# A change to a kernel

A Trainium2 kernel in raw Bass. Each change is traced through the code before it is run; then its result is given, and at the end why.

## The inputs

From the reference program:

~~~python
D_MODEL = 2048
BATCH = 1
SEQ = 256
DEPTH = 2
N_EVEN = (DEPTH + 1) // 2
N_ODD = DEPTH // 2
EPS = 1e-6
ROPE_BASE = 10000.0
S5_WIDTH = 512
S5_GROUP = 16
S5_GROUPS = S5_WIDTH // S5_GROUP
S5_STATE = 64
RET_HEADS = 6
RET_HEAD_DIM = 256
RET_WIDTH = RET_HEADS * RET_HEAD_DIM
RET_CHUNK = 128
EVEN_IN = S5_WIDTH + 4 * RET_WIDTH
MLA_HEADS = 16
MLA_NOPE = 128
MLA_ROPE = 64
MLA_V = 128
MLA_Q_RANK = 512
MLA_KV_RANK = 512
MLA_DOWN = MLA_Q_RANK + MLA_KV_RANK + MLA_ROPE
ATTN_BLOCK = 128
D_FF = 5632
CONV_WIDTH = 3
kernel_name = "hybrid_s5_retention_mla_convffn"
~~~

The reference program's inputs, by name, type and shape:

~~~text
x: float32 [1, 256, 2048]
ln_mix_even: float32 [1, 2048]
w_in_even: float32 [1, 2048, 6656]
s5_lambda_re: float32 [1, 32, 64]
s5_lambda_im: float32 [1, 32, 64]
s5_log_dt: float32 [1, 32]
s5_b_re: float32 [1, 32, 64, 16]
s5_b_im: float32 [1, 32, 64, 16]
s5_c_re: float32 [1, 32, 16, 64]
s5_c_im: float32 [1, 32, 16, 64]
s5_d: float32 [1, 512]
s5_glu_w: float32 [1, 512, 512]
s5_glu_b: float32 [1, 512]
ret_norm: float32 [1, 1536]
w_out_even: float32 [1, 2048, 2048]
ln_mix_odd: float32 [1, 2048]
mla_w_down: float32 [1, 2048, 1088]
mla_q_norm: float32 [1, 512]
mla_w_uq: float32 [1, 512, 3072]
mla_kv_norm: float32 [1, 512]
mla_w_ukv: float32 [1, 512, 4096]
w_out_odd: float32 [1, 2048, 2048]
ln_ffn: float32 [2, 2048]
ffn_w_up: float32 [2, 2048, 11264]
ffn_conv_w: float32 [2, 3, 11264]
ffn_conv_b: float32 [2, 11264]
ffn_w_down: float32 [2, 5632, 2048]
ln_final: float32 [2048]
~~~

## The kernel

This version passes the check below. Parts that the changes do not touch are left out, as marked.

~~~python
import math
from contextlib import ExitStack
import numpy as np
import concourse.bass as bass
from concourse import mybir
P = 128
T = 256
D = 2048
KD = D // P
S5W, S5G, S5H, S5P = 512, 32, 16, 64
RH, RD = 6, 256
MH, MN, MR, MV = 16, 128, 64, 128
# ... lines 13 to 16 left out
GS = FS // 2
GK = 2 * GS
# ... lines 19 to 21 left out
SLOTS = 4
# ... lines 23 to 38 left out
def at(c, s=0, r=None):
    return c if r is None else r * s + c
def build(nc, A, out):
# ... lines 42 to 46 left out
    with ctx:
        def sb(name, shape, dt=fp32, c=ctx):
            return c.enter_context(nc.sbuf_tensor(name, shape, dt))
        def sem(name):
            return ctx.enter_context(nc.semaphore(name))
# ... lines 52 to 54 left out
        raw = sb("raw", [P, SLOTS, 2048])
        hi = sb("hi", [P, SLOTS, 1024], f32r)
        lo = sb("lo", [P, SLOTS, 1024], f32r)
# ... lines 58 to 82 left out
        S = sb("S", [P, 3, 2, 2, T], fp32, even)
# ... lines 84 to 118 left out
        KN = sb("KN", [P, 2, T], fp32, odd)
        QX = sb("QX", [P, T], fp32, odd)
        QRp = sb("QRp", [P, T], fp32, odd)
        KX = sb("KX", [P, T], fp32, odd)
        KRz = sb("KRz", [P, 2, T], fp32, odd)
        rt = sb("rt", [P, 2, T], fp32, odd)
        st8 = sb("st8", [P, 2, 6], fp32, odd)
        rc = sb("rc", [P, T], fp32, odd)
        cn = sb("cn", [P, 2, 2, T], fp32, odd)
        odd.close()
        Cf = C8[:, :, :].rearrange("p k t -> p (k t)")
        V2 = Cf[:, 0:4 * P].rearrange("p (h n) -> p h n", h=2)
        Sc = Cf[:, 4 * P:10 * P].rearrange("p (h n) -> p h n", h=2)
        PT = Cf[:, 10 * P:16 * P].rearrange("p (h n) -> p h n", h=2)
        ffn = ExitStack()
        YF = sb("YF", [P, GK, 2 * T], f32r, ffn)
        apad = sb("apad", [P, 2, 2, T + 2], fp32, ffn)
        cvo = sb("cvo", [P, 2, 2, T], fp32, ffn)
        sg = sb("sg", [P, 2, T], fp32, ffn)
        hid = sb("hid", [P, 2, T], fp32, ffn)
        cw = sb("cw", [P, FS, 16], fp32, ffn)
# ... lines 140 to 145 stand in the diff
        PS = ctx.enter_context(nc.psum_tensor("PS", [P, 8, 512], fp32))
        raw_full = [sem(f"raw_full{i}") for i in range(SLOTS)]
        raw_first = sem("raw_first")
        hi_ready = sem("hi_ready")
        lo_ready = sem("lo_ready")
        piece_done = sem("piece_done")
        bank_free = sem("bank_free")
        x_in = [sem(f"x_in{i}") for i in range(4)]
        small_in = sem("small_in")
        ones_set = sem("ones_set")
        sq_ready = sem("sq_ready")
        sq_added = sem("sq_added")
        ssq_ready = sem("ssq_ready")
        sum_done = sem("sum_done")
        last_sq = sem("last_sq")
        fin_pool = sem("fin_pool")
        var_ready = sem("var_ready")
        sd_ready = sem("sd_ready")
        rn_ready = sem("rn_ready")
        rt_done = sem("rt_done")
        rt_ready = sem("rt_ready")
# ... lines 167 to 170 left out
        pair = lambda e: 2 * ((e + (e >= OO_E0)) % 2)
        @block.sync
        def _(sp):
            def load(u, s, r, src, n):
                if u >= SLOTS:
                    sp.wait_ge(lo_ready, at(2 * (u - SLOTS) + 2, 2 * s, r))
                sp.dma_start(raw[:, u % SLOTS, 0:n], src).then_inc(raw_full[u % SLOTS], 16)
# ... lines 178 to 244 left out
        near_ready = sem("near_ready")
        prod_ready = sem("prod_ready")
        comb_done = sem("comb_done")
        cneg_ready = sem("cneg_ready")
        bu_done = sem("bu_done")
        bu_copied = sem("bu_copied")
        w_ready = sem("w_ready")
        z_ready = sem("z_ready")
        c_done = sem("c_done")
        y5_ready = sem("y5_ready")
        ge_ready = sem("ge_ready")
        gluw_in = sem("gluw_in")
        glu_done = sem("glu_done")
        glu_sig = sem("glu_sig")
        glu_mul = sem("glu_mul")
        glu_hi = sem("glu_hi")
        glu_lo = sem("glu_lo")
        conv_in = sem("conv_in")
        cws_ready = sem("cws_ready")
        cv_ready = sem("cv_ready")
        vc_ready = sem("vc_ready")
        silu_ready = sem("silu_ready")
# ... lines 267 to 272 stand in the diff
        cvar_ready = sem("cvar_ready")
        csd_ready = sem("csd_ready")
        ct_ready = sem("ct_ready")
        ch_ready = sem("ch_ready")
        cl_ready = sem("cl_ready")
        sw_done = sem("sw_done")
        kb_free = sem("kb_free")
        v2_ready = sem("v2_ready")
        kr_ready = sem("kr_ready")
        qx_ready = sem("qx_ready")
        qr_ready = sem("qr_ready")
        sc_done = sem("sc_done")
        sc_read = sem("sc_read")
        mx_ready = sem("mx_ready")
        ex_ready = sem("ex_ready")
        pn_ready = sem("pn_ready")
        pt_done = sem("pt_done")
        pt_ready = sem("pt_ready")
        at_done = sem("at_done")
        ah_ready = sem("ah_ready")
        al_ready = sem("al_ready")
        qn_ready = sem("qn_ready")
# ... lines 295 to 299 left out
        def _(act):
            def split(p, s, r, kind="std"):
# ... lines 302 to 305 left out
                else:
                    act.wait_ge(raw_full[u % SLOTS], at(16 * (u // SLOTS + 1), 2 * s, r))
                if p >= SLOTS:
                    act.wait_ge(piece_done, at(p - SLOTS + 1, s, r))
                act.activation(hi[:, p % SLOTS, 0:n], raw[:, u % SLOTS, off:off + n], ACT.Copy).then_inc(hi_ready, 1)
# ... lines 311 to 319 left out
            def round_x(n, j, s=0, r=None):
                act.wait_ge(xt_ready, at(8 * n + j + 1, s, r))
                x = XS[:, 2 * j:2 * j + 2, :] if r is None else XS[:, ds(r * (2 * s) + 2 * j, 2), :]
                act.activation(x[:, :, 0:T], txn[:, j % 2, :, :], ACT.Copy).then_inc(xh_ready, 1)
# ... lines 324 to 348 left out
            act.activation(rtok[:, :], PS[:, 7, T:T + 2], ACT.Copy).then_inc(rt_ready, 1)
            def even_head(r, h0, s5, glu=False):
# ... lines 351 to 360 left out
                def stage():
                    if h0 == 1:
                        act.wait_ge(bank_free, 2)
# ... lines 364 to 366 left out
                    act.activation(Bst[:, :, :], BT[:, 0, :, :] if r is None else
                                   BT[:, ds(r + (h0 - 1), 1), :, :].rearrange("p a b c -> p (a b) c"), ACT.Copy)
                    act.activation(Ust[:, :], U[:, 0, :] if r is None else
                                   U[:, ds(r + (h0 - 1), 1), :].rearrange("p a t -> p (a t)"), ACT.Copy).then_inc(staged, 1)
                def phasor_products(b, k, j):
# ... lines 372 to 376 left out
                    for m in range(2):
                        blk = slice(m0 + m, m0 + m + 1) if r is None else ds(r * 4 + (m0 + m), 1)
                        x = (E32[:, :, blk, :].rearrange("p a b n -> p a (b n)") if j == 0 else E[:, k, :, m, 0:n])
                        for ri, g in enumerate((g1, g2)):
                            ins = act.activation(g[:, :, m, 0:n], x, ACT.Copy, scale=ph[:, 5 + j, ri, blk])
# ... lines 382 to 410 left out
                act.wait_ge(piece_done, at(p0 + 12, 16, r))
                act.wait_ge(bank_free, at(e0 + 2, 4, r))
                act.activation(Vr[:, 0, :], PS[:, pair(e0 + 2), 0:T], ACT.Copy, scale=rtok[:, 0:1])
                act.activation(Vr[:, 1, :], PS[:, pair(e0 + 2) + 1, 0:T], ACT.Copy, scale=rtok[:, 1:2]).then_inc(bank_free, 1)
                if h0 == 0:
                    act.wait_ge(bt_psum, 8)
                    for b in range(2):
                        act.activation(BT[:, 2 * b:2 * b + 2, :, :].rearrange("p a b c -> p (a b c)"),
                                       PS[:, 6 + b, :], ACT.Copy).then_inc(bt_ready, 1)
# ... lines 420 to 426 left out
                for i in range(4):
# ... lines 428 to 434 left out
                    if glu and i == 1:
                        act.wait_ge(glu_mul, 1)
                        act.activation(Y5[:, :, 0:T], sigs, ACT.Copy).then_inc(glu_hi, 1)
            def root_and_gate(r, g):
                act.wait_ge(ovar_ready, at(g + 1, 1, r))
                act.activation(nwt[:, 1, :], nwt[:, 0, :], ACT.Sqrt).then_inc(osd_ready, 1)
                act.wait_ge(bank_free, at(6 + 4 * g, 4, r))
                act.activation(kq[:, :, :], Gr[:, :, :], ACT.Silu).then_inc(gs_ready, 1)
            def round_y(r, g):
                act.wait_ge(yt_ready, at(g + 1, 1, r))
                dsty = YE[:, 2 * g:2 * g + 2, 0:T] if r is None else YE[:, ds(r * 2 + 2 * g, 2), 0:T]
                act.activation(dsty, txn[:, 0, :, :], ACT.Copy).then_inc(yh_ready, 1)
            even_head(None, 0, False)
            even_head(None, 1, True)
            with act.Fori(0, 2) as r:
                even_head(r, 2, True)
            even_head(None, 4, True)
            even_head(None, 5, False, True)
            root_and_gate(None, 5)
            round_y(None, 5)
            def out_projection(n, p0):
                with act.Fori(0, 3) as r:
                    for i in range(2):
                        splits(p0 + 4 * i + 4, 8, r)
                        round_x(n, i, 2, r)
                splits(p0 + 28)
                round_x(n, 6)
                splits(p0 + 32, kinds=("std",) * 3)
                round_x(n, 7)
                split(p0 + 35, 0, None)
            def feed_forward(layer, n, p0, e0):
                for half in range(2):
# ... lines 467 to 479 stand in the diff
                            ins = act.activation(cvo[:, 1, t, :], apad[:, 1, t, 2:T + 2], ACT.Identity,
                                                 bias=cws[:, 4 * t + 11:4 * t + 12], scale=cws[:, 4 * t + 10:4 * t + 11])
                        ins.then_inc(vc_ready, 1)
                        if last:
                            split(q + 12, 0, None, "down")
                        act.wait_ge(cv_ready, at(s0 + j0 + 1, 1, r))
                        if s0 + j0:
                            act.wait_ge(hid_ready, at(s0 + j0, 1, r))
                        act.activation(sg[:, :, :], cvo[:, 0, :, :], ACT.Silu).then_inc(silu_ready, 1)
                        if last:
                            split(q + 13, 0, None, "down")
                        act.wait_ge(hid_ready, at(s0 + j0 + 1, 1, r))
                        if r is None:
                            dh = YF[:, 2 * j0:2 * j0 + 2, 0:T]
                        else:
                            dh = YF[:, ds(r * 2 + 2 * j0, 2), 0:T]
                        act.activation(dh, hid[:, :, :], ACT.Copy).then_inc(hh_ready, 1)
                    up(None, 0, ("std",) * 4, half == 0)
                    with act.Fori(0, GS - 2) as r:
                        up(r, 1, ("std",) * 4, False)
                    up(None, GS - 1, ("down",) * 4, False, True)
# ... lines 501 to 517 left out
            act.wait_ge(piece_done, F0_P0)
            act.wait_ge(bank_free, F0_E0)
            act.dma_start(cw[:, :, :], A["conv"][0, :, :, :]).then_inc(conv_in, 16)
            feed_forward(0, 1, F0_P0, F0_E0)
            act.wait_ge(piece_done, MD_P0)
            act.wait_ge(bank_free, MD_E0)
# ... lines 524 to 526 left out
            def csquare(j):
                act.wait_ge(bank_free, MD_E0 + (2 + j if j else 1))
# ... lines 529 to 535 left out
            def round_c(j):
                act.wait_ge(ct_ready, j + 1)
                act.activation(CS[:, 2 * j:2 * j + 2, 0:T], cn[:, j % 2, :, :], ACT.Copy).then_inc(ch_ready, 1)
# ... lines 539 to 565 left out
            def attended(r, c0):
                for h in range(2):
                    act.wait_ge(pt_done, at(2 * c0 + h + 1, 4, r))
                    act.activation(PT[:, h, :], PS[:, 6 + h, 0:3 * P], ACT.Copy).then_inc(pt_ready, 1)
                act.wait_ge(at_done, at(c0 + 1, 2, r))
                dy = YO[:, 2 * c0:2 * c0 + 2, 0:T] if r is None else YO[:, ds(r * 4 + 2 * c0, 2), 0:T]
                act.activation(dy, PS[:, 3, :].rearrange("p (a t) -> p a t", a=2), ACT.Copy).then_inc(ah_ready, 1)
            def keys(r, c0):
                if c0:
                    act.wait_ge(sc_done, at(2 * c0, 4, r))
                act.activation(KN[:, :, :], PS[:, 3:5, 0:T], ACT.Copy).then_inc(kb_free, 1)
            def query_rope(r, c0):
                act.wait_ge(qr_ready, at(c0 + 1, 2, r))
                act.activation(QX[:, :], PS[:, 2, 0:T], ACT.Copy).then_inc(qx_ready, 1)
            def copy_values():
                act.activation(V2[:, :, :], PS[:, 5, :].rearrange("p (a t) -> p a t", a=2),
                               ACT.Copy).then_inc(v2_ready, 1)
            def pair_body(r, c0, last=False):
                p0 = MP_P0 + 4 * c0
                splits(p0 + 2, 8, r, ("std",) * 2)
                act.wait_ge(piece_done, at(p0 + 2, 8, r))
# ... lines 587 to 589 left out
                act.wait_ge(piece_done, at(p0 + 4, 8, r))
# ... lines 591 to 593 left out
            act.wait_ge(piece_done, MP_P0 + 2)
# ... lines 595 to 598 left out
            act.wait_ge(piece_done, MP_P0 + 4)
# ... lines 600 to 610 left out
            act.wait_ge(piece_done, F1_P0)
            act.wait_ge(bank_free, F1_E0)
            act.dma_start(cw[:, :, :], A["conv"][1, :, :, :]).then_inc(conv_in, 16)
            feed_forward(1, 3, F1_P0, F1_E0)
            act.wait_ge(bank_free, F1_E0 + 2 * (2 * GS + 8))
            act.activation(lot, H[:, 14:16, :], ACT.Square).then_inc(last_sq, 1)
            act.wait_ge(var_ready, 5)
            act.activation(nwt[:, 1, 0:2], nwt[:, 0, 0:2], ACT.Sqrt).then_inc(sd_ready, 1)
            act.wait_ge(fin_norm, 2)
            act.activation(rn[:, :], PS[:, 6, 0:T], ACT.Copy).then_inc(rn_ready, 1)
            for k in range(8):
                j = (0, 5, 1, 2, 6, 3, 4, 7)[k]
                if j < FINAL_DVE:
                    act.wait_ge(fin_ready, j + 1)
                else:
                    act.wait_ge(fin_pool, j - FINAL_DVE + 1)
                act.dma_start(out[:, 2 * j:2 * j + 2, :], H[:, 2 * j:2 * j + 2, :]).then_inc(stored, 16)
            act.wait_ge(stored, 16 * 8)
        @block.vector
        def _(dve):
            V = nc.vector
            def split(p, s, r, kind="std"):
                u = p // 2
                off, n = geometry(kind, p)
                dve.wait_ge(hi_ready, at(p + 1, s, r))
                V.tensor_tensor(lo[:, p % SLOTS, 0:n], raw[:, u % SLOTS, off:off + n], f(hi[:, p % SLOTS, 0:n]),
                                ALU.subtract).then_inc(lo_ready, 1)
# ... lines 638 to 647 stand in the diff
                    for t in range(2):
                        c = VEC["g_fin"] + 2 * j0 + t
                        ht, g, k = ((H[:, 2 * j0 + t, :], vec[:, c:c + 1], XF[:, 2 * j0 + t, :]) if r is None else
                                    (H[:, ds(r * 4 + (2 * j0 + t), 1), :].rearrange("p a t -> p (a t)"),
                                     vec[:, ds(r * 4 + c, 1)],
                                     XF[:, ds(r * 4 + (2 * j0 + t), 1), :].rearrange("p a t -> p (a t)")))
                        V.tensor_scalar(k, ht, g, None, ALU.mult)
                elif n is not None:
                    dve.drain()
                    x_pair(n, j0, r)
                    x_low(n, j0, r)
            def x_pair(n, j, r=None):
                c = (VEC["g_even"], VEC["g_ffn"], VEC["g_odd"], VEC["g_ffn"] + KD)[n] + 2 * j
                for t in range(2):
                    if r is None:
                        h, g = H[:, 2 * j + t, :], vec[:, c + t:c + t + 1]
                    else:
                        h, g = H[:, ds(r * 4 + (2 * j + t), 1), :].rearrange("p a t -> p (a t)"), vec[:, ds(r * 4 + (c + t), 1)]
                    ins = V.tensor_scalar(txn[:, j % 2, t, :], h, g, None, ALU.mult)
                ins.then_inc(xt_ready, 1)
            def x_low(n, j, r=None):
                dve.wait_ge(xh_ready, at(8 * n + j + 1, 2, r))
                x = XS[:, 2 * j:2 * j + 2, :] if r is None else XS[:, ds(r * 4 + 2 * j, 2), :]
                V.tensor_tensor(x[:, :, T:2 * T], txn[:, j % 2, :, :], f(x[:, :, 0:T]), ALU.subtract).then_inc(xl_ready, 1)
            rn2 = rn[:, :].unsqueeze(1).broadcast_to([P, 2, T])
            def scale_banks(d, p_end, e, sp_=0, r=None):
# ... lines 674 to 679 stand in the diff
                newton(out_, tmp, nwt[:, 0, :], nwt[:, 1, :])
            def newton(out_, tmp, var, sd):
                V.reciprocal(out_, sd)
                dve.drain()
                V.tensor_tensor(tmp, out_, out_, ALU.mult)
                dve.drain()
                V.scalar_tensor_tensor(out=tmp, in0=tmp, scalar=-0.5, in1=var, op0=ALU.mult, op1=ALU.mult)
                dve.drain()
                V.scalar_tensor_tensor(out=out_, in0=tmp, scalar=1.5, in1=out_, op0=ALU.add, op1=ALU.mult)
                dve.drain()
            def token_norm():
                newton(nwt[:, 2, 0:2], nwt[:, 2, 2:4], nwt[:, 0, 0:2], nwt[:, 1, 0:2])
                for tt_ in range(2):
                    ins = V.tensor_scalar(rdiag[:, tt_, :], ident[:, :], nwt[:, 2, tt_:tt_ + 1], None, ALU.mult)
                ins.then_inc(diag_ready, 1)
            def root(n):
                dve.wait_ge(sum_done, n + 1)
                inv_rms(PS[:, 7, 0:T], D, var_ready, sd_ready, n + 1)
            def first_step(n, p):
                splits(p, kinds=("std",) * 2)
                root(n)
# ... lines 701 to 745 left out
            def s5_phasor():
                cs, sn, a, b, c, d_, e_, g_ = (col(i) for i in (3, 4, 5, 6, 7, 8, 9, 10))
# ... lines 748 to 758 left out
                tt(e_, sn, c, ALU.mult)
                tt(ph[:, 0, 0, :], d_, e_, ALU.subtract)
                tt(e_, sn, b, ALU.mult)
                tt(g_, cs, c, ALU.mult)
                V.tensor_tensor(ph[:, 0, 1, :], e_, g_, ALU.add).then_inc(ph_ready, 1)
# ... lines 764 to 803 left out
            scale_banks(U[:, 0:2, :], 7, 0)
            splits(8, kinds=("std",) * 2)
            scale_banks(U[:, 2:4, :], 8, 1)
# ... lines 807 to 811 left out
            def even_head(r, h0, s5, glu=False):
# ... lines 813 to 815 left out
                def rotate(d, p_end, e):
                    dve.drain()
                    dve.wait_ge(piece_done, at(p_end, 16, r))
                    b = pair(e)
                    ra, rb = txn[:, 0], txn[:, 1]
                    V.tensor_tensor(ra, PS[:, b:b + 2, 0:T], cosR[:, :].unsqueeze(1).broadcast_to([P, 2, T]), ALU.mult)
                    V.tensor_tensor(rb, PS[:, b:b + 2, 0:T], sinR[:, :].unsqueeze(1).broadcast_to([P, 2, T]),
                                    ALU.mult).then_inc(bank_free, 1)
# ... lines 824 to 893 left out
            def gate_and_variance(r, g):
                scale_banks(Gr[:, :, :], 24 + 16 * g, 5 + 4 * g, 16, r)
# ... lines 896 to 925 left out
            def out_projection(n, p0, e0):
                with dve.Fori(0, 3) as r:
                    for i in range(2):
                        splits(p0 + 4 * i + 4, 8, r)
                        add_residual(p0 + 4 * i + 4, e0 + i, 8, 2, r, i, n)
                splits(p0 + 28)
                add_residual(p0 + 28, e0 + 6, 0, 0, None, 6, n)
                splits(p0 + 32, kinds=("std",) * 3)
                add_residual(p0 + 32, e0 + 7, 0, 0, None, 7, n)
                split(p0 + 35, 0, None)
            def feed_forward(layer, n, p0, e0):
                for half in range(2):
                    p = p0 + half * (UPP + DNP)
                    e = e0 + half * (2 * GS + 8)
                    s0 = (2 * layer + half) * GS
                    def up(r, j0, kinds, first, last=False):
                        q = p + 8 * j0
                        if first:
                            first_step(n, q + 4)
                            dve.sem_inc(rn_ready, 1)
                        else:
# ... lines 947 to 955 stand in the diff
                        for i in (1, 0):
                            for t in range(2):
                                V.scalar_tensor_tensor(out=cvo[:, 1, t, :], in0=apad[:, 1, t, i:T + i],
                                                       scalar=cws[:, 8 + 4 * t + i:9 + 4 * t + i], in1=cvo[:, 1, t, :],
                                                       op0=ALU.mult, op1=ALU.add)
                            dve.drain()
                        dve.wait_ge(silu_ready, at(s0 + j0 + 1, 1, r))
                        V.tensor_tensor(hid[:, :, :], sg[:, :, :], cvo[:, 1, :, :], ALU.mult).then_inc(hid_ready, 1)
                        if last:
                            split(q + 13, 0, None, "down")
                        dve.wait_ge(hh_ready, at(s0 + j0 + 1, 1, r))
                        if r is None:
                            y = YF[:, 2 * j0:2 * j0 + 2, :]
                        else:
                            y = YF[:, ds(r * 2 + 2 * j0, 2), :]
                        V.tensor_tensor(y[:, :, T:2 * T], hid[:, :, :], f(y[:, :, 0:T]), ALU.subtract).then_inc(hl_ready, 1)
                    up(None, 0, ("std",) * 4, half == 0)
                    with dve.Fori(0, GS - 2) as r:
                        up(r, 1, ("std",) * 4, False)
                    up(None, GS - 1, ("down",) * 4, False, True)
                    q = p + UPP
# ... lines 977 to 993 stand in the diff
            V.memset(apad[:, :, :, 0:2], 0.0)
            feed_forward(0, 1, F0_P0, F0_E0)
            def cnorm(w):
                dve.wait_ge(csum_done, w + 2)
                if w == 0:
                    inv_rms(PS[:, 6, 0:T], RANK, cvar_ready, csd_ready, 1, out_=rc[:, :])
                else:
                    V.tensor_scalar(nwt[:, 0, 0:2], PS[:, 7, 0:2], 1.0 / RANK, EPS, ALU.mult, ALU.add).then_inc(cvar_ready, 1)
                    dve.wait_ge(csd_ready, 2)
                    newton(rct[:, 2:4], nwt[:, 2, 0:2], nwt[:, 0, 0:2], nwt[:, 1, 0:2])
                    V.tensor_scalar(rct[:, 0:2], rct[:, 2:4], (MN + MR) ** -0.5, None, ALU.mult)
            def c_pair(j):
                g = VEC[("kvn", "qn")[j // 2]] + 2 * (j % 2)
                for t in range(2):
                    o, x, w = cn[:, j % 2, t, :], C8[:, 2 * j + t, :], vec[:, g + t:g + t + 1]
                    if j < 2:
                        ins = V.scalar_tensor_tensor(out=o, in0=x, scalar=w, in1=rc[:, :], op0=ALU.mult, op1=ALU.mult)
                    else:
                        ins = V.tensor_scalar(o, x, w, None, ALU.mult)
                ins.then_inc(ct_ready, 1)
            def c_low(j):
# ... lines 1015 to 1026 left out
            def c_banks(j):
                scale_banks(C8[:, 2 * j:2 * j + 2, :], MD_P0 + (6 + 4 * j if j else 4), MD_E0 + (1 + j if j else 0))
# ... lines 1029 to 1033 left out
            dve.wait_ge(piece_done, q + 6)
            V.tensor_tensor(KX[:, :], PS[:, pair(MD_E0 + 1), 0:T], rn[:, :], ALU.mult).then_inc(bank_free, 1)
# ... lines 1036 to 1112 left out
            V.memset(apad[:, :, :, 0:2], 0.0)
# ... lines 1114 to 1123 left out
        def _(pool):
            G = nc.gpsimd
            def sum_squares(n, e, pairs=KD // 2):
# ... lines 1127 to 1129 left out
                with pool.Fori(0, pairs) as r:
                    pool.drain()
                    pool.wait_ge(bank_free, r + (e + 1))
# ... lines 1133 to 1138 left out
            def s5_magnitude():
# ... lines 1140 to 1152 left out
                def exp(o, z, a, b, c):
# ... lines 1154 to 1164 left out
                    for e_ in (b, a):
                        ts(c, e_, 127.0, 8388608.0, ALU.add, ALU.mult)
# ... lines 1167 to 1243 left out
            def feed_forward(layer, n, e0):
                for half in range(2):
                    e = e0 + half * (2 * GS + 8)
                    s0 = (2 * layer + half) * GS
# ... lines 1248 to 1250 left out
                    def convolve(r, j0):
                        s = GS * half + j0
                        if s0 + j0:
                            pool.wait_ge(hid_ready, at(s0 + j0, 1, r))
# ... lines 1255 to 1257 left out
                        pool.wait_ge(bank_free, at(e + 2 * j0 + 1, 2, r))
                        w = lambda i: cws[:, 0:8].rearrange("p (t c) -> p t c", t=2)[:, :, i:i + 1].broadcast_to([P, 2, T])
                        for i in (1, 0):
                            G.tensor_tensor(ctmp[:, i, :, :], apad[:, 0, :, i:T + i], w(i), ALU.mult)
                        for t in range(2):
                            G.tensor_scalar(cvo[:, 0, t, :], apad[:, 0, t, 2:T + 2], cws[:, 4 * t + 2:4 * t + 3],
# ... lines 1264 to 1268 left out
                    if s0 == 0:
# ... lines 1270 to 1276 left out
            sum_squares(1, OE_E0)
            feed_forward(0, 2, F0_E0)
            def swap_halves(x):
                for i in range(4):
                    pool.dma_start(QS[32 * i:32 * i + 32, :], x[32 * (i ^ 1):32 * (i ^ 1) + 32, :]).then_inc(sw_done, 16)
            pool.wait_ge(bank_free, MD_E0 + 2)
            swap_halves(KX)
            pool.wait_ge(qr_ready, 1)
            for c in range(8):
                pool.wait_ge(qx_ready, c + 1)
                swap_halves(QX)
            sum_squares(3, OO_E0)
            feed_forward(1, 4, F1_E0)
            pool.wait_ge(rn_ready, 3)
            for j in range(FINAL_DVE, 8):
                G.tensor_tensor(H[:, 2 * j:2 * j + 2, :], XF[:, 2 * j:2 * j + 2, :], rnb, ALU.mult).then_inc(fin_pool, 1)
        @block.tensor
        def _(pe):
            mm = nc.tensor.matmul
            def tile(p, k, n, c, width=256):
                o = k * width + c
                return hi[:, p % SLOTS, o:o + P], lo[:, p % SLOTS, o:o + P]
# ... lines 1299 to 1328 stand in the diff
            def norm_sum(n):
                pe.wait_ge(ssq_ready, n)
                mm(PS[:, 7, 0:T], ones[:, :], acc[:, 0, :], start=True, stop=False)
                mm(PS[:, 7, 0:T], ones[:, :], acc[:, 1, :], start=False, stop=True).then_inc(sum_done, 1)
            def final_norm():
                pe.wait_ge(ssq_ready, 4)
                for tt in range(2):
                    for t in range(4):
                        if tt == 0 and t == 2:
                            pe.wait_ge(last_sq, 1)
                        ins = mm(PS[:, 7, tt:tt + 1], sums[:, t, tt * P:(tt + 1) * P], ones[:, 0:1], start=t == 0, stop=t == 3)
                ins.then_inc(sum_done, 1)
                pe.wait_ge(diag_ready, 1)
                for bank, o in ((7, T), (6, 0)):
                    for tt in range(2):
                        ins = mm(PS[:, bank, o + tt * P:o + (tt + 1) * P], ones[:, :], rdiag[:, tt, :], start=True, stop=True)
                    ins.then_inc(fin_norm, 1)
            def x_squares(c):
                pe.wait_ge(sq_ready, c + 1)
                for k in range(4):
                    ins = mm(PS[:, 7, 0:T], ones[:, :], (sT1, sT2)[c % 2][:, k // 2, k % 2, :], start=c == 0 and k == 0,
                             stop=c == 3 and k == 3)
                ins.then_inc(sq_added if c < 3 else sum_done, 1)
            def x_split(n):
                return lambda i: pe.wait_ge(xl_ready, 8 * n + 2 * i + 2)
            pe.wait_ge(ones_set, 1)
            for p in range(8):
                if p % 2 == 0:
                    x_split(0)(p // 2)
                std_piece(p, p // 2, pair(p % 2), XSk)
# ... lines 1359 to 1361 left out
            pe.wait_ge(bank_free, 1)
            for t in range(2):
                ins = mm(PS[:, 7, T + t:T + t + 1], rn[:, t * P:(t + 1) * P], ident[:, 0:1], start=True, stop=True)
# ... lines 1365 to 1375 left out
            def even_head(r, h0, s5, glu=False):
# ... lines 1377 to 1379 left out
                def b_u(m0):
# ... lines 1381 to 1387 left out
                    for ri in range(2):
                        for m in (m0, m0 + 1):
                            ins = mm(PS[:, BU[m], ri * T:(ri + 1) * T], Bst[32 * m:32 * m + 32, ri, :],
                                     Ust[32 * m:32 * m + 32, :], start=True, stop=True)
                    ins.then_inc(bu_done, 2)
                def c_x(k):
# ... lines 1394 to 1398 left out
                    for i, (c, x) in enumerate(((0, sT2[:, 0]), (2, sB[:, 1]), (1, sB[:, 0]), (1, sT2[:, 1]))):
                        for m in range(2):
                            q = 2 * k + m
                            ins = mm(PS[32 * q:32 * q + 32, 6, 0:T], Cst[:, q, c, :], x[:, m, :], start=i == 0, stop=i == 3)
# ... lines 1403 to 1408 left out
                def after_q(i):
                    if glu and i > 1:
# ... lines 1411 to 1413 left out
                        for k in range(KR):
                            ins = mm(PS[:, 6 + t // 2, (t % 2) * T:(t % 2 + 1) * T], gluw[:, k, t * P:(t + 1) * P], U[:, k, :],
                                     start=k == 0, stop=k == KR - 1)
                        ins.then_inc(glu_done, 1)
                step(p0, e0, XSk, 16, 4, r, after=after_k)
                step(p0 + 4, e0 + 1, XSk, 16, 4, r, after=after_q)
                pe.wait_ge(bank_free, at(e0 + 1, 4, r))
                b = pair(e0 + 2)
                for i in range(4):
                    p = p0 + 8 + i
                    piece(p, 16, r)
                    for tt in range(2):
                        for k in range(4):
                            kk = 4 * i + k
                            xh = XS[:, kk, tt * P:(tt + 1) * P]
                            xl = XS[:, kk, T + tt * P:T + (tt + 1) * P]
                            wh, wl = hi[:, p % SLOTS, k * T:(k + 1) * T], lo[:, p % SLOTS, k * T:(k + 1) * T]
                            mm(PS[:, b + tt, 0:T], xh, wh, start=kk == 0, stop=False)
                            mm(PS[:, b + tt, 0:T], xh, wl, start=False, stop=False)
                            ins = mm(PS[:, b + tt, 0:T], xl, wh, start=False, stop=kk == KD - 1)
                    ins.then_inc(piece_done, 1)
# ... lines 1435 to 1446 left out
                for k in range(2):
                    mm(PS[:, 4, 0:T], KRo[:, k, 0:P], QRo[:, k, :], start=k == 0, stop=k == 1)
                for k in range(2):
                    ins = mm(PS[:, 4, T:T + P], KRo[:, k, P:T], QRo[:, k, P:T], start=k == 0, stop=k == 1)
                ins.then_inc(s_done, 1)
                def after_g(i):
                    if i == 1:
                        pe.wait_ge(pm_ready, H_(1, 1))
                        pe.wait_ge(bank_free, at(e0 + 3, 4, r))
# ... lines 1456 to 1459 left out
                        for t in range(2):
                            mm(PS[:, 5, t * T:(t + 1) * T], Vr[:, 0, t * P:(t + 1) * P], Pm[:, 0:T], start=True, stop=False)
                            ins = mm(PS[:, 5, t * T + P:(t + 1) * T], Vr[:, 1, t * P:(t + 1) * P], Pm[:, T:T + P],
                                     start=False, stop=True)
                        ins.then_inc(o_done, 1)
                    if i == 3:
                        pe.wait_ge(osq_ready, H_(1, 1))
                        for t in range(2):
                            ins = mm(PS[:, 4, 0:T], ones[:, :], sq[:, t, :], start=t == 0, stop=t == 1)
                        ins.then_inc(osum_done, 1)
                step(p0 + 12, e0 + 3, XSk, 16, 4, r, after=after_g)
            even_head(None, 0, False)
            even_head(None, 1, True)
            with pe.Fori(0, 2) as r:
                even_head(r, 2, True)
            even_head(None, 4, True)
            even_head(None, 5, False, True)
            YEk = lambda k: Y5[:, k, :] if k < KR else YE[:, k - KR, :]
            YOk = lambda k: YO[:, k, :]
            def out_projection(p0, e0, mov, before):
                step(p0, e0, mov, before=before)
                step(p0 + 4, e0 + 1, mov)
                with pe.Fori(0, 3) as r:
                    for i in range(2, 4):
                        step(p0 + 4 * i, e0 + i, mov, 8, 2, r)
            def feed_forward(layer, n, p0, e0):
                for half in range(2):
                    p = p0 + half * (UPP + DNP)
# ... lines 1488 to 1500 stand in the diff
                        for i in range(8):
                            pc = q + 8 * i0 + i
                            u, part = i // 2, i % 2
                            pe.wait_ge(hi_ready, at(pc + 1, 16, r))
                            if r is None and i0 == 0 and u in (0, 2):
                                pe.wait_ge(hl_ready, s0 + ((u // 2) * GS + (6, GS)[part] + 1) // 2)
# ... lines 1507 to 1513 stand in the diff
                                             kk + k == GK - 1)
                            ins.then_inc(piece_done, 1)
                    down(0, None)
                    down(1, None)
                    with pe.Fori(0, 3) as r:
                        down(2, r)
                        down(3, r)
            def even_inputs(i):
                if i == 0:
                    pe.wait_ge(glu_lo, 1)
                if i in (1, 3):
                    pe.wait_ge(yl_ready, RH - (i == 1))
            out_projection(OE_P0, OE_E0, YEk, even_inputs)
            feed_forward(0, 1, F0_P0, F0_E0)
            q = MD_P0
            def c_squares(j):
                pe.wait_ge(csq_ready, j + 1)
                for t in range(2):
                    ins = mm(PS[:, 6 + j // 2, 0:T], ones[:, :], txn[:, j % 2, t, :], start=j % 2 == 0 and t == 0,
                             stop=j % 2 == 1 and t == 1)
                ins.then_inc(csum_done, 1)
            step(q, MD_E0, XSk, before=x_split(2), after=lambda i: norm_sum(2) if i == 2 else None)
            for i in range(2):
                pc = q + 4 + i
                piece(pc, 0, None)
                if i == 0:
                    pe.wait_ge(bank_free, MD_E0)
                for k in range(8):
                    by_high(pair(MD_E0 + 1), hi[:, pc % SLOTS, k * P:(k + 1) * P], XS[:, 8 * i + k, :], 8 * i + k == 0)
                for k in range(8):
                    ins = by_low(pair(MD_E0 + 1), lo[:, pc % SLOTS, k * P:(k + 1) * P], XS[:, 8 * i + k, :], 8 * i + k == KD - 1)
                ins.then_inc(piece_done, 1)
            def query_squares():
                pe.wait_ge(csq_ready, 4)
                for tt in range(2):
                    for j in range(2):
                        for t in range(2):
                            ins = mm(PS[:, 7, tt:tt + 1], txn[:, j, t, tt * P:(tt + 1) * P], ones[:, 0:1],
                                     start=j + t == 0, stop=j + t == 2)
                ins.then_inc(csum_done, 1)
            step(q + 6, MD_E0 + 2, XSk, after=lambda i: c_squares(0) if i == 2 else None)
            step(q + 10, MD_E0 + 3, XSk, after=lambda i: c_squares(1) if i == 2 else None)
            step(q + 14, MD_E0 + 4, XSk)
            def queries(p0, c0, r):
# ... lines 1558 to 1561 left out
                else:
                    pe.wait_ge(lo_ready, p0 + 4)
                    pe.wait_ge(bank_free, MD_E0 + 5)
                    pe.wait_ge(cl_ready, 4)
                for b in range(3):
                    for half in (hi, lo):
                        for k in range(KR):
                            pc = p0 + (2 if c0 == 0 else 0) + k // 2
                            o = (k % 2) * 3 * P + b * P
                            if half is hi:
                                by_high(b, hi[:, pc % SLOTS, o:o + P], CS[:, 4 + k, :], k == 0)
                            else:
                                ins = by_low(b, lo[:, pc % SLOTS, o:o + P], CS[:, 4 + k, :], k == KR - 1)
                ins.then_inc(piece_done, 2)
            def keys_values(p0, c0, r):
                if c0 == 0:
                    pe.wait_ge(lo_ready, p0 + 2)
                    pe.wait_ge(cl_ready, 2)
                    pe.wait_ge(bank_free, MD_E0 + 4)
# ... lines 1581 to 1584 left out
                w = lambda x, k: x[:, (p0 + (2 if c0 else 0) + k // 2) % SLOTS, (k % 2) * 512:(k % 2 + 1) * 512].rearrange("p (h c) -> p h c", h=2)
                for h in range(2):
                    for k in range(KR):
                        by_high(3 + h, w(hi, k)[:, h, 0:P], CS[:, k, :], k == 0)
                    for k in range(KR):
                        by_low(3 + h, w(lo, k)[:, h, 0:P], CS[:, k, :], k == KR - 1)
                for tt in range(2):
# ... lines 1592 to 1594 left out
                    for k in range(KR):
                        xh, xl = CS[:, k, tt * P:(tt + 1) * P], CS[:, k, T + tt * P:T + (tt + 1) * P]
                        mm(o, xh, w(hi, k)[:, :, P:2 * P], start=k == 0, stop=False)
                        mm(o, xl, w(hi, k)[:, :, P:2 * P], start=False, stop=False)
                    for k in range(KR):
                        ins = mm(o, CS[:, k, tt * P:(tt + 1) * P], w(lo, k)[:, :, P:2 * P], start=False, stop=k == KR - 1)
                ins.then_inc(piece_done, 2)
            def scores(c0, r):
                pe.wait_ge(kb_free, at(c0 + 1, 2, r))
                pe.wait_ge(qr_ready, at(c0 + 2, 2, r))
                for h in range(2):
                    if c0:
                        pe.wait_ge(pt_ready, at(2 * c0 + h - 1, 4, r))
                    for qt in range(2):
                        o = PS[:, 6 + h, 0:P] if qt == 0 else PS[:, 6 + h, P:3 * P]
                        n = P * (qt + 1)
                        mm(o, QN[:, h, qt * P:(qt + 1) * P], KN[:, h, 0:n], start=True, stop=False)
                        ins = mm(o, QRp[:, qt * P:(qt + 1) * P], KRz[:, h, 0:n], start=False, stop=True)
                    ins.then_inc(sc_done, 1)
            def attend(c0, r, kb):
# ... lines 1615 to 1621 left out
                for h in range(2):
                    pe.wait_ge(pt_ready, at(2 * c0 + h + 1, 4, r))
                    mm(PS[:, 3, h * T:(h + 1) * T], V2[:, 0, h * P:(h + 1) * P], PT[:, h, 0:T], start=True, stop=False)
                    ins = mm(PS[:, 3, h * T + P:(h + 1) * T], V2[:, 1, h * P:(h + 1) * P], PT[:, h, T:3 * P],
# ... lines 1626 to 1732 left out
~~~

## The check

Each version is built for the chip and then run in the instruction-level simulator with its race detector on. The run must end, and the outputs must be finite and agree with the reference within bounds. A version can fail by a data race, a semaphore race, a deadlock, NaN or inf, wrong values, a read of memory that it has not written, or a refusal by the build. The simulator fills memory that was never written with NaN and refuses most reads of bytes that still belong to an earlier tile.

## Change 1, to the kernel above

~~~diff
--- before.py
+++ after.py
@@ -140,6 +140,7 @@
         cws = sb("cws", [P, 16], fp32, ffn)
         ctmp = sb("ctmp", [P, 2, 2, T], fp32, ffn)
         XF = sb("XF", [P, KD, T], fp32, ffn)
+        low = sb("low", [P, 2, T], fp32, ffn)
         ffn.close()
         rnb = rn[:, :].unsqueeze(1).broadcast_to([P, 2, T])
         FINAL_DVE = 5
@@ -267,6 +268,8 @@
         hid_ready = sem("hid_ready")
         hh_ready = sem("hh_ready")
         hl_ready = sem("hl_ready")
+        half_ready = sem("half_ready")
+        low_free = sem("low_free")
         odd_loads = sem("odd_loads")
         csq_ready = sem("csq_ready")
         csum_done = sem("csum_done")
@@ -467,13 +470,21 @@
                     p = p0 + half * (UPP + DNP)
                     e = e0 + half * (2 * GS + 8)
                     s0 = (2 * layer + half) * GS
+                    def low_half(r, p_end, e_, count):
+                        act.wait_ge(piece_done, at(p_end, 8, r))
+                        if count:
+                            act.wait_ge(low_free, at(count, 2, r))
+                        b = pair(e_)
+                        act.activation(low[:, :, :], PS[:, b:b + 2, T:2 * T], ACT.Copy).then_inc(half_ready, 1)
                     def up(r, j0, kinds, first, last=False):
                         q = p + 8 * j0
                         if first:
                             first_step(n, q + 4)
                         else:
                             splits(q + 4, 8, r)
+                        low_half(r, q + 4, e + 2 * j0, 2 * (s0 + j0))
                         splits(q + 8, 8, r, kinds)
+                        low_half(r, q + 8, e + 2 * j0 + 1, 2 * (s0 + j0) + 1)
                         act.wait_ge(cws_ready, at(s0 + j0 + 1, 1, r))
                         act.wait_ge(bank_free, at(e + 2 * j0 + 2, 2, r))
                         for t in range(2):
@@ -638,10 +649,13 @@
             def splits(p, s=0, r=None, kinds=("std",) * 4):
                 for i, k in enumerate(kinds):
                     split(p + i, s, r, k)
-            def add_residual(p_end, e, sp_, se, r, j0, n=None):
+            def add_residual(p_end, e, sp_, se, r, j0, n=None, wide=False):
                 dve.wait_ge(piece_done, at(p_end, sp_, r))
                 b = pair(e)
                 h = H[:, 2 * j0:2 * j0 + 2, :] if r is None else H[:, ds(r * 4 + 2 * j0, 2), :]
+                if wide:
+                    V.tensor_tensor(h, h, PS[:, b:b + 2, T:2 * T], ALU.add)
+                    dve.drain()
                 V.tensor_tensor(h, h, PS[:, b:b + 2, 0:T], ALU.add).then_inc(bank_free, 1)
                 if n == 4:
                     dve.drain()
@@ -674,6 +688,12 @@
                 dve.wait_ge(piece_done, at(p_end, sp_, r))
                 b = pair(e)
                 V.tensor_tensor(d, PS[:, b:b + 2, 0:T], rn2, ALU.mult).then_inc(bank_free, 1)
+            def scale_halves(d, count, e, r):
+                dve.wait_ge(half_ready, at(count, 2, r))
+                b = pair(e)
+                V.tensor_tensor(low[:, :, :], low[:, :, :], PS[:, b:b + 2, 0:T], ALU.add).then_inc(bank_free, 1)
+                dve.drain()
+                V.tensor_tensor(d, low[:, :, :], rn2, ALU.mult).then_inc(low_free, 1)
             def inv_rms(psum, width, var_sem, sd_sem, count, out_=rn[:, :], tmp=nwt[:, 2, :]):
                 V.tensor_scalar(nwt[:, 0, :], psum, 1.0 / width, EPS, ALU.mult, ALU.add).then_inc(var_sem, 1)
                 dve.wait_ge(sd_sem, count)
@@ -947,9 +967,9 @@
                             splits(q + 4, 8, r)
                         if s0 + j0:
                             dve.wait_ge(cv_ready, at(s0 + j0, 1, r))
-                        scale_banks(apad[:, 0, :, 2:T + 2], q + 4, e + 2 * j0, 8, r)
+                        scale_halves(apad[:, 0, :, 2:T + 2], 2 * (s0 + j0) + 1, e + 2 * j0, r)
                         splits(q + 8, 8, r, kinds)
-                        scale_banks(apad[:, 1, :, 2:T + 2], q + 8, e + 2 * j0 + 1, 8, r)
+                        scale_halves(apad[:, 1, :, 2:T + 2], 2 * (s0 + j0) + 2, e + 2 * j0 + 1, r)
                         if last:
                             split(q + 12, 0, None, "down")
                         dve.wait_ge(vc_ready, at(s0 + j0 + 1, 1, r))
@@ -977,17 +997,17 @@
                     ed = e + 2 * GS
                     m = n + 1 if half == 1 else None
                     splits(q + 6, kinds=("down",) * 6)
-                    add_residual(q + 8, ed, 0, 0, None, 0, m)
+                    add_residual(q + 8, ed, 0, 0, None, 0, m, True)
                     with dve.Fori(0, 3) as r:
                         for i in (1, 2):
                             splits(q + 8 * i + 4, 16, r, ("down",) * 8)
-                            add_residual(q + 8 * i + 8, ed + i, 16, 2, r, i, m)
+                            add_residual(q + 8 * i + 8, ed + i, 16, 2, r, i, m, True)
                     splits(q + 60, kinds=("down",) * 4)
                     if half == 0:
                         splits(q + 64)
                     elif n < 3:
                         splits(q + 64, kinds=("std",) * 3)
-                    add_residual(q + 64, ed + 7, 0, 0, None, 7, m)
+                    add_residual(q + 64, ed + 7, 0, 0, None, 7, m, True)
                     if half == 1 and n < 3:
                         split(q + 67, 0, None)
             out_projection(1, OE_P0, OE_E0)
@@ -1299,30 +1319,32 @@
             def by_high(bank, wh, x, first):
                 mm(PS[:, bank, 0:T], wh, x[:, 0:T], start=first, stop=False)
                 mm(PS[:, bank, 0:T], wh, x[:, T:2 * T], start=False, stop=False)
+            def by_high_wide(bank, wh, x, first):
+                mm(PS[:, bank, :], wh, x, start=first, stop=False)
             def by_low(bank, wl, x, last):
                 return mm(PS[:, bank, 0:T], wl, x[:, 0:T], start=False, stop=last)
             def piece(p, s, r):
                 pe.wait_ge(lo_ready, at(p + 1, s, r))
-            def std_piece(p, i, bank, mov, s=0, r=None, nk=4, pieces=4):
+            def std_piece(p, i, bank, mov, s=0, r=None, nk=4, pieces=4, high=by_high):
                 pe.wait_ge(hi_ready, at(p + 1, s, r))
                 for ft in range(2):
                     for k in range(nk):
                         kk = i * nk + k
                         wh, _ = tile(p, k, nk, ft * P)
-                        by_high(bank + ft, wh, mov(kk), kk == 0)
+                        high(bank + ft, wh, mov(kk), kk == 0)
                 piece(p, s, r)
                 for ft in range(2):
                     for k in range(nk):
                         _, wl = tile(p, k, nk, ft * P)
                         ins = by_low(bank + ft, wl, mov(i * nk + k), i == pieces - 1 and k == nk - 1)
                 ins.then_inc(piece_done, 1)
-            def step(p, e, mov, s=0, se=0, r=None, before=None, after=None):
+            def step(p, e, mov, s=0, se=0, r=None, before=None, after=None, high=by_high):
                 if e >= 2:
                     pe.wait_ge(bank_free, at(e - 1, se, r))
                 for i in range(4):
                     if before:
                         before(i)
-                    std_piece(p + i, i, pair(e), mov, s, r)
+                    std_piece(p + i, i, pair(e), mov, s, r, high=high)
                     if after:
                         after(i)
             XSk = lambda k: XS[:, k, :]
@@ -1488,13 +1510,13 @@
                     e = e0 + half * (2 * GS + 8)
                     s0 = (2 * layer + half) * GS
                     if half == 0:
-                        step(p, e, XSk, before=x_split(n), after=lambda i: norm_sum(n) if i == 2 else None)
+                        step(p, e, XSk, before=x_split(n), after=lambda i: norm_sum(n) if i == 2 else None, high=by_high_wide)
                     else:
-                        step(p, e, XSk)
-                    step(p + 4, e + 1, XSk)
+                        step(p, e, XSk, high=by_high_wide)
+                    step(p + 4, e + 1, XSk, high=by_high_wide)
                     with pe.Fori(0, GS // 2) as r:
                         for j in range(4):
-                            step(p + 8 + 4 * j, e + 2 + j, XSk, 16, 4, r)
+                            step(p + 8 + 4 * j, e + 2 + j, XSk, 16, 4, r, high=by_high_wide)
                     q, ed = p + UPP, e + 2 * GS
                     def down(i0, r):
                         pe.wait_ge(bank_free, at(ed + i0 - 1, 2, r))
@@ -1507,7 +1529,7 @@
                             ft = u % 2
                             kk = (u // 2) * GS + part * 6
                             for k in range((6, 5)[part]):
-                                by_high(pair(ed + i0) + ft, hi[:, pc % SLOTS, k * P:(k + 1) * P], YF[:, kk + k, :], kk + k == 0)
+                                by_high_wide(pair(ed + i0) + ft, hi[:, pc % SLOTS, k * P:(k + 1) * P], YF[:, kk + k, :], kk + k == 0)
                             piece(pc, 16, r)
                             for k in range((6, 5)[part]):
                                 ins = by_low(pair(ed + i0) + ft, lo[:, pc % SLOTS, k * P:(k + 1) * P], YF[:, kk + k, :],
~~~

### Trace

1. Hunks in order.
   - Allocation: `low` [P,2,T] fp32, 2048 bytes per partition, last in the `ffn` stack.
   - Semaphores: `half_ready`, `low_free`.
   - Scalar engine: `low_half` copies `PS[:, b:b+2, T:2*T]` into `low`, twice per `up`.
   - Vector engine, `add_residual`: with `wide`, a first add of columns T:2T, then a drain.
   - Vector engine, `scale_halves`: `low += PS[.., 0:T]`, drain, times `rn2`. It replaces both `scale_banks` calls of `up`.
   - Vector engine, down: three `add_residual` calls gain `True`.
   - Tensor engine: `by_high_wide` writes a whole bank; `high=` is passed through `std_piece` and `step`.
   - Tensor engine: the up steps and `down` use the wide form.

2. Is the arithmetic unchanged? Before, columns 0:T held wh·xh + wh·xl + wl·xh. Now wh meets all 512 columns of `x`, so 0:T holds wh·xh and T:2T holds wh·xl. `by_low` adds wl·xh to 0:T only. The up path adds the halves before multiplying by `rn2`; the down path adds both into `H`. Only the rounding order changes. Every wide producer must have a consumer of both halves. The up steps are p, p+4 and the loop of `GS // 2` trips of four. The down weight parts 6+5 give GS=11, so that is 2+20=22 steps, and the Vector engine's `up` runs 1+9+1=11 times with two `scale_halves` each: 22. Down has 1+6+1=8 groups, all `True`. Out-projection and the MD steps keep the default `high=by_high` and narrow readers. The sums agree.

3. Is the wide matmul legal? `XS` is read as 0:T and T:2T by the old code, so `x` is [P,512]; `YF` is declared `[P, GK, 2 * T]`. The Trainium skill's TensorE page gives a moving operand up to 128×512 and an output of at most 512, one bank. `PS[:, bank, :]` is 512 fp32, exactly 2 KiB. Legal.

4. What of the flags? `start=first` is true at kk==0, clearing the bank's bits and overwriting all 512 columns. Later wide matmuls accumulate across both halves, and `by_low` with start=False adds on 0:T. Columns T:2T never get a `stop=True`. The Trainium skill's PSUM page says the last-matmul flag has no observable effect, and that a synchronised read of a partial sum is allowed. The bits stay right, because each bank has one group and nothing printed starts another group in it before the banks are freed.

5. Are the low halves of `x` ready at the wide read? For half 0, `x_split(n)` waits `xl_ready` at 8n+2i+2 before piece i, which reads `XS` tiles 4i..4i+3, two pairs. For `down`, `hl_ready` is waited for before pieces u=0 and u=2, and that semaphore marks the low write of `YF`. The old `by_high` consumed these same bytes at the same point, so no read moved ahead of its wait.

6. Does the Scalar engine read the bank at the right time? First trip, j0=0: `low_half(r, q + 4, e, 0)` waits piece_done q+4, meaning pieces q..q+3, the whole step, are finished. The second waits q+8 for bank pair e+1. In the loop, q=p+8, with r adding 8 per trip; r=4 waits p+44, step e+10. e+2·j0+2r keeps its parity, so the fixed `pair(e_)` is right. The last, j0=10, waits p+84 and p+88. All match.

7. Can two engines meet in a bank? The Scalar engine reads T:2T while the Vector engine would read 0:T of the same bank, which the PSUM page calls a collision even between reads. `dve.wait_ge(half_ready, at(count, 2, r))` precedes the Vector read, and `half_ready` is attached to the Scalar copy itself. The `bank_free` increment rides on that Vector read, so the Tensor engine's `pe.wait_ge(bank_free, at(e - 1, se, r))` covers both readers. In `add_residual` both reads are on the Vector engine, and only the second increments. That line closes the Tensor overwrite.

8. Is `low` protected? Counts from zero: copy 1 has no wait, half_ready=1; `scale_halves` count 1, low_free=1; copy 2 waits low_free 1; count 2; j0=1 copy waits 2. Middle r=4, j0=1, s0=0: waits low_free 10 and 11, Vector counts 11 and 12. Layer 1, half 0: s0=22, first copy waits 44, after 22 pairs. Last: s0=33, j0=10, waits 86 and 87, reaching 88. `low_free` is on the second tensor_tensor, the final reader. Between its two instructions stands `dve.drain()`, needed since the Vector page says same-engine read after write is unsafe. Each new semaphore has one incrementing engine and one waiting engine, so no mixed increments.

9. Does `H` need more than the one drain? The first wide add writes `h`, the drain follows, the second reads it. Readers gated by `bank_free` see only the completed sum.

10. Is there a cycle? The Scalar engine splits q+4..q+7, the last already waiting piece_done q+4, so `low_half` adds no new Tensor dependence. The Vector engine splits the same pieces, then waits half_ready. The second copy needs the first low_free, which needs the Vector engine past `cv_ready` s0+j0; the Scalar engine itself waited for that value in the previous `up`. Vector splits q+8 need `hi_ready` already issued before the second copy. Tensor pieces q+4..q+7 need bank_free e+2j0, all from earlier trips. At the last, `down` splits reach q+11 on both engines before the second eviction, with the same pattern. In the first trip, `first_step` precedes the copy on both queues; parts of its body are left out, but the new waits come after it.

11. Operands: the new Vector instructions each take one PSUM tensor at most, fp32, in place or dense; the Scalar copy is PSUM fp32 to SBUF fp32. Allowed.

12. Does the new address hurt? The listed `ffn` tiles with `low` come to 45056+4128+4096+2048+2048+1408+64+4096+16384+2048=81376 bytes. The persistent tiles and the sizes of the other stacks are largely left out, so no total can be formed. The bytes may have belonged to even or odd tiles. The first copy follows `act.wait_ge(piece_done, F0_P0)` and `bank_free, F0_E0`, likewise for F1. Leaving FFN 0, the last Vector use precedes later `bank_free` increments. The waits of `odd_loads` are left out and cannot be judged.

13. Weighing: no fault appears in the printed lines. The riskiest new access is the Scalar read of T:2T beside the Vector read of the same bank, closed by the `half_ready` wait. What remains open is room and aliasing for 2 KiB in unseen allocation lines. The forecast is that the version passes.

Verdict before the run: it passes the check (chance of passing: 77 in 100).

### Result

The version failed with a data race.

~~~text
RaceCondition: Single-core race (core 0)
READ(apad) without proper synchronization with prior op WRITE(apad) which is DVE instruction #463, but this READ is only synchronized with DVE instructions through #462.
Prior Instruction I-4285 : DVE TensorTensor out=[dt.float32@apad_set+2:[[1032, 128], [258, 2], [1, 256]]] in=[dt.float32@low_set:[[512, 128], [1, 512]], dt.float32@rn_set:[[256, 128], [0, 2], [1, 256]]] op=AluOpType.mult  update:S[low_free]++1
Current Instruction I-6625 :  PL TensorTensor wait:S[bank_free]>=35 out=[dt.float32@ctmp_set+512:[[1024, 128], [1, 512]]] in=[dt.float32@apad_set+1:[[1032, 128], [258, 2], [1, 256]], dt.float32@cws_set+1:[[16, 128], [4, 2], [0, 256]]] op=AluOpType.mult 
~~~

## Trying a fix

Vector instruction #463, the multiply of `scale_halves` that writes `apad`, carries `low_free`. The Pool multiply in `convolve` reads `apad[:, 0]` after only `bank_free` >= 35. In the old `scale_banks` one instruction both wrote `apad` and incremented `bank_free`, so that count covered the write. The change put `bank_free` on the add into `low`, one Vector instruction earlier. The wait therefore reaches #462 at most, and the drain orders only the Vector queue. The Scalar engine has the same slip: it reads `apad[:, 1]` for `cvo` after `bank_free` at `e + 2 * j0 + 2`. Both readers need the completion of the multiply. `low_free` already gives it, at 2(s0+j0)+1 for the first half and 2(s0+j0)+2 for the second. Waiting there leaves `bank_free` on the last PSUM read, as the change meant.

~~~diff
--- before.py
+++ after.py
@@ -487,5 +487,5 @@
                         low_half(r, q + 8, e + 2 * j0 + 1, 2 * (s0 + j0) + 1)
                         act.wait_ge(cws_ready, at(s0 + j0 + 1, 1, r))
-                        act.wait_ge(bank_free, at(e + 2 * j0 + 2, 2, r))
+                        act.wait_ge(low_free, at(2 * (s0 + j0) + 2, 2, r))
                         for t in range(2):
                             ins = act.activation(cvo[:, 1, t, :], apad[:, 1, t, 2:T + 2], ACT.Identity,
@@ -1276,5 +1276,5 @@
                         G.tensor_copy(cws[:, :], src).then_inc(cws_ready, 1)
                         pool.drain()
-                        pool.wait_ge(bank_free, at(e + 2 * j0 + 1, 2, r))
+                        pool.wait_ge(low_free, at(2 * (s0 + j0) + 1, 2, r))
                         w = lambda i: cws[:, 0:8].rearrange("p (t c) -> p t c", t=2)[:, :, i:i + 1].broadcast_to([P, 2, T])
                         for i in (1, 0):
~~~

Each reader of `apad` now waits for the increment on the multiply that wrote its half. The counts run from 1 and 2 to 87 and 88 at s0=33, j0=10. Only the Vector engine increments `low_free`, in order, and neither wait precedes work that its increment needs, so no semaphore race or cycle shows. No space is added. The left-out waits around the reused bytes of `low` remain the main risk; a pass is more likely than not. Chance of passing: 80 in 100.

The patched version passed the check.

The run confirms that both changed waits together pass the check, which is a cure; the patched version was not run on a chip. The Scalar hunk was not tested alone. No wide matmul and no early bank release is given up. "Each reader of `apad` now waits" is too broad: the Vector taps on `apad[:, 1]` wait on `vc_ready`, raised after the Scalar engine's new wait.

## Why change 1 failed

In the kernel before the change `scale_banks` wrote `d` and raised `bank_free` in one instruction, so the count meant both "bank read" and "`apad` written". The rule comes from the message and the code: an increment on a compute instruction vouches for its own instruction and earlier compute instructions of the same engine, not for a later write. The Trainium skill's architecture page agrees that engines run in parallel and synchronise only through semaphores. A chip could be harmed: Pool may read old `apad` while the drain and multiply are pending (not run).

The trace in hindsight. Step 7 read the moved increment only as a release of PSUM: "The `bank_free` increment rides on that Vector read, so the Tensor engine's ... covers both readers." That is true for the banks, but it assumed that `bank_free` had no other meaning. Step 8 followed `low` and stopped at `low_free`. Step 9 looked at readers gated by `bank_free` only for `H`. No step visited the readers of `apad`.

Two printed lines would have shown the fault: `pool.wait_ge(bank_free, at(e + 2 * j0 + 1, 2, r))` ahead of the `apad[:, 0, ...]` reads, and the Scalar engine's `act.wait_ge(bank_free, at(e + 2 * j0 + 2, 2, r))` ahead of its `apad[:, 1, ...]` read. The message does not name the second; the patched version changes both waits.

The counts in steps 2, 6 and 8 and the byte sum in step 12 stand on recount. The conclusion in step 13 does not.

To carry over. When one instruction that raised a semaphore is split in two, list every wait on that semaphore and check what each waiter reads next. An increment left on the first half no longer announces what the second half writes.
